# A change to a kernel

A Trainium2 kernel in raw Bass. Each change is traced through the code before it is run; then its result is given, and at the end why.

## The inputs

From the reference program:

~~~python
D_MODEL = 2048
BATCH = 1
SEQ = 256
DEPTH = 1
PLE_DIM = 256
A_HEADS = 16
A_KV_GROUPS = 4
A_REP = A_HEADS // A_KV_GROUPS
HEAD_DIM = 64
A_WIDTH = A_HEADS * HEAD_DIM
A_KV_WIDTH = A_KV_GROUPS * HEAD_DIM
CMP_LEN = 32
CMP_STRIDE = 16
CMP_RATIO = CMP_LEN // CMP_STRIDE
SEL_BLOCK = 64
SEL_TOP_N = 16
WINDOW = 512
Q_BLOCK = 128
FORCE_BONUS = 1000.0
B_WIDTH = D_MODEL // 2
B_GROUPS = 8
B_GROUP_DIM = B_WIDTH // B_GROUPS
B_CHUNK = 128
N_BRANCHES = 2
NEG = -1e30
EPS = 1e-6
IN_SPLITS = [A_WIDTH,
             6 * A_KV_WIDTH,
             3 * A_HEADS,
             A_WIDTH,
             2 * B_WIDTH,
             B_WIDTH,
             N_BRANCHES * D_MODEL]
IN_WIDTH = int(sum(IN_SPLITS))
SPLIT_IDX = [int(c) for c in np.cumsum(IN_SPLITS)[:-1]]
DEPTH_2 = 2
N_META = 16
GRID_W = 64
EPS_2 = 1e-5
N_EVEN = (DEPTH_2 + 1) // 2
N_ODD = DEPTH_2 // 2
SSD_HEAD_DIM = 64
SSD_WIDTH = D_MODEL
SSD_HEADS = SSD_WIDTH // SSD_HEAD_DIM
SSD_GROUPS = 8
SSD_STATE = 128
def setup_inputs(seed=0):
    out = dict(first_inputs(seed))
    for name, value in second_inputs(seed + 1).items():
        if name != "x":
            out[name + "_2"] = value
    return out
def setup_inputs(seed=0):
    import zlib
    import numpy as np
    out = dict(_drawn_inputs(seed))
    spreads = {}
    factors = {'cmp_pe_k': 8.0,
     'cmp_w1_k': 3.673,
     'cmp_w2_k': 3.627,
     'cmp_pe_v': 5.703,
     'ln_v_g': 7.526,
     'ln_v_b': 8.0,
     'sgu_b': 4.974,
     'e_norm_g_2': 3.155,
     'e_conv_b_2': 3.18,
     'e_ssd_norm_g_2': 4.87,
     'e_dw_b_2': 7.323,
     'e_ln_g_2': 8.0,
     'e_ln_b_2': 8.0,
     'o_norm_g_2': 8.0,
     'o_rpb_2': 8.0,
     'final_norm_g_2': 22.166,
     'e_D_2': 37.911}
    for name, (base, spread) in spreads.items():
        noise = np.random.default_rng([zlib.crc32(name.encode()), seed]).standard_normal(out[name].shape)
        drawn = base * np.exp(spread * noise) if base else spread * noise
        out[name] = __import__('jax').numpy.asarray(drawn.astype(out[name].dtype))
    for name, factor in factors.items():
        out[name] = (out[name] * factor).astype(out[name].dtype)
    return out
~~~

## The kernel

This version passes the check below. Parts that the changes do not touch are left out, as marked.

~~~python
from contextlib import ExitStack
import concourse.bass as bass
from concourse import mybir
F = mybir.dt.float32
R = mybir.dt.float32r
ALU = mybir.AluOpType
ACT = mybir.ActivationFunctionType
AX = mybir.AxisListType
ds = bass.ds
P = 128
D = 2048
DT = D // P
S1 = 256
META = 16
T2 = S1 + META
HD = 64
NEG = -1e30
UNITS = 32
HEADS, GROUPS = 16, 4
CMP_LEN, CMP_STRIDE = 32, 16
NC = S1 // CMP_STRIDE - 1
# ... lines 22 to 26 left out
SH, SG, SN = 32, 8, 128
K5, K31 = 5, 31
EPS2 = 1e-5
GRID = 64
# ... lines 31 to 48 left out
SEED = 3
# ... lines 50 to 57 left out
        self.name, self.its, self.chunks, self.pairs, self.c0, self.p0 = name, its, chunks, pairs, c0, p0
        self.end = c0 + chunks
        self.ppi = pairs // its if its else pairs
ST = {}
_c = _p = 0
for _n, _i, _k, _q in _STREAMS:
    ST[_n] = Stream(_n, _i, _k, _q, _c, _p)
# ... lines 65 to 69 left out
KIND = [n if n in NARROW or n == "ple" else "" for n in STREAM_OF]
_SPLITS = [("h1", 4), ("p", 1), ("oa1", 4), ("ob1", 4), ("merged", 4), ("x1", 4), ("h2", 4), ("h2s", 4), ("ya", 4),
           ("yb", 4), ("h3", 4), ("o3", 4)]
SPL = {}
_g = 0
for _n, _k in _SPLITS:
    SPL[_n] = (_g, _k)
    _g += _k
LO_ENGINE = {"kvc": "pool", "gg": "pool", "xs": "pool", "bc": "pool", "z2": "pool"}
LO = []
_done = {"dve": 0, "pool": 0}
for _n in STREAM_OF:
    for _h in range(2):
# ... lines 83 to 90 stand in the diff
        self.eng, self.sem, self.n = eng, sem, 0
    def do(self, ins):
        ins.then_inc(self.sem, 1)
        self.n += 1
    def sync(self, back=0):
        self.eng.wait_ge(self.sem, self.n - back)
def build(nc, A, out):
    with ExitStack() as ctx:
# ... lines 99 to 101 left out
        def S(name):
            if name not in sems:
                sems[name] = ctx.enter_context(nc.semaphore(name))
            return sems[name]
# ... lines 106 to 112 left out
        ident = sb("ident", [P, P])
        ones = sb("ones", [P, P])
        triF = sb("tri_f", [P, P])
        triB = sb("tri_b", [P, P])
# ... lines 117 to 122 left out
        Dcol = sb("d_cols", [P, DT])
        AN = 20352
        arena = sb("arena", [P, AN])
        ps = ctx.enter_context(nc.psum_tensor("ps", [P, 8, 512], F))
        def ar(off, *dims):
            n = 1
            for d in dims:
                n *= d
            assert off + n <= AN, (off, dims)
            v = arena[:, off:off + n]
            if len(dims) == 1:
                return v
            names = "abcd"[:len(dims)]
            kw = {names[i]: dims[i] for i in range(len(dims))}
            return v.rearrange(f"p ({' '.join(names)}) -> p {' '.join(names)}", **kw)
# ... lines 138 to 192 left out
        GU = ar(0, DT, T2)
        XBC = ar(4352, 32, T2)
        XS = ar(4352, DT, T2)
        ZB2 = ar(8704, DT, T2)
        q = 13056
# ... lines 198 to 222 stand in the diff
        KT = ar(0, DT, T2)
        VO = ar(4352, 3, D)
        QO = ar(10496, DT, S1)
        q = 14592
        BIAS = ar(q, 6, 2, T2)
# ... lines 228 to 237 left out
        bias_dram = nc.dram_tensor("bias_by_column", [SH, GRID, 7, GRID], F, kind="Internal").ap()
        cum_dram = nc.dram_tensor("cum_rows", [2 * SH, T2], F, kind="Internal").ap()
# ... lines 240 to 248 left out
        SRC = {"kvc": (W_in, AW, 0), "qa": (W_in, 0, 0), "qb": (W_in, AW // 2, 0),
# ... lines 250 to 280 left out
        def load_chunk(sp_eng, s, i, dst, src):
# ... lines 282 to 284 left out
            sp_eng.dma_start(dst, src).then_inc(landed[c % RING], 16)
        def load_stream(sp_eng, name, between=None):
            s = ST[name]
            w, col, row = SRC[name]
            per = s.chunks // s.pairs
            for i in range(s.chunks):
                r = row + 8 * (i % per)
                at = col + 256 * (i // per)
                load_chunk(sp_eng, s, i, wide[(s.c0 + i) % RING], w[:, r:r + 8, at:at + 256])
                if between is not None:
                    between(i)
        def split_hi(act, c, n):
            if c >= CHUNKS:
                return
            if n == 0:
                act.wait_ge(landed[c % RING], 16 * (c // RING + 1))
            if c >= 2:
                same = KIND[c] == KIND[c - 2]
                act.wait_ge(half_done, 2 * c + n - 3 if same else 2 * c - 2)
            nc.scalar.activation(half_view(whi[c % 2], c, n), half_view(raw[c % RING], c, n), ACT.Copy).then_inc(hi_ready, 1)
        def split_lo(eng, kind, c, n):
            if c >= CHUNKS or LO[2 * c + n][0] != kind:
                return
            own = nc.vector if kind == "dve" else nc.gpsimd
            eng.wait_ge(hi_ready, 2 * c + n + 1)
            own.tensor_tensor(half_view(wlo[c % 2], c, n), half_view(raw[c % RING], c, n), half_view(whi[c % 2], c, n).bitcast(F),
                              ALU.subtract).then_inc(lo_sem[kind], 1)
        def halves(eng, kind, c):
            for n in range(2):
                if kind == "act":
                    split_hi(eng, c, n)
                else:
                    split_lo(eng, kind, c, n)
# ... lines 318 to 332 left out
        def multiply(pe, s, i, n, NT, off=0, tile0=0, need=None):
            cpp = s.chunks // s.pairs
            c = s.c0 + i
            j = i // cpp
            b = 2 * ((s.p0 + j) % 2)
            if n == 0 and i % cpp == 0 and s.p0 + j >= 2:
                pe.wait_ge(acc_free, s.p0 + j - 1)
            lo_wait(pe, c, n)
            for k in range(8):
                t = tile0 + 8 * (i % cpp) + k
                if need is not None and n == 0 and j == 0:
                    g0, groups = SPL[need]
                    per = 8 * cpp // groups
                    if (t - tile0) % per == 0:
                        pe.wait_ge(ml_ready, g0 + (t - tile0) // per + 1)
                wh = hi8[c % 2][:, k, n * P:(n + 1) * P]
                wl = lo8[c % 2][:, k, n * P:(n + 1) * P]
                xh, xl = MH[:, t, off:off + NT], ML[:, t, off:off + NT]
                o = ps[:, b + n, 0:NT]
                nc.tensor.matmul(o, wh, xh, start=(i % cpp == 0 and k == 0), stop=False)
                nc.tensor.matmul(o, wh, xl, start=False, stop=False)
                mm = nc.tensor.matmul(o, wl, xh, start=False, stop=(i % cpp == cpp - 1 and k == 7))
            mm.then_inc(half_done, 1)
        def stream_pe(pe, name, NT=S1, off=0, tile0=0, need=None, lo=0, hi=None):
            s = ST[name]
            for i in range(lo, s.chunks if hi is None else hi):
                for n in range(2):
                    multiply(pe, s, i, n, NT, off, tile0, need)
# ... lines 361 to 377 left out
        def split_op_act(act, name, src, hi, per, free_at=0, only=None):
# ... lines 379 to 381 left out
            for g in range(n) if only is None else [only]:
                act.wait_ge(src_ready, g0 + g + 1)
                nc.scalar.activation(hi(g), src(g), ACT.Copy).then_inc(mh_ready, 1)
        def split_op_dve(dve, name, src, hi, lo, g):
            g0, n = SPL[name]
            dve.wait_ge(mh_ready, g0 + g + 1)
            nc.vector.tensor_tensor(lo(g), src(g), hi(g).bitcast(F), ALU.subtract).then_inc(ml_ready, 1)
# ... lines 389 to 391 left out
        def op(t, NT, n=4, tile0=0, off=0):
# ... lines 393 to 405 left out
        def lo_scaled(dve, name, src, row, g):
            g0, _ = SPL[name]
            dve.wait_ge(mh_ready, g0 + g + 1)
            for t in range(4 * g, 4 * g + 4):
                x = src(t)
                NT = x.shape[-1]
# ... lines 412 to 414 left out
        def square_pair(act, e, j, src):
            if j >= 3:
                act.wait_ge(sq_used, 7 * e + j - 2)
            nc.scalar.activation(SQZ[:, 0 if j == 0 else 1 + j % 2, :, 0:src.shape[-1]], src, ACT.Square).then_inc(sq_done, 1)
        def sum_pair(dve, e, j, NT):
# ... lines 420 to 422 left out
            nc.vector.tensor_tensor(SQZ[:, 0, :, 0:NT], SQZ[:, 0, :, 0:NT], SQZ[:, 1 + j % 2, :, 0:NT], ALU.add).then_inc(sq_used, 1)
# ... lines 424 to 430 left out
        def _(sp_eng):
            for tt in range(2):
                nc.sync.dma_start(xnat[:, tt], A["x"][0, P * tt:P * tt + P, :]).then_inc(S(f"x_landed_{tt}"), 16)
                if tt == 0:
                    nc.sync.dma_start(NGB, bass.AP(A["norm_g"].tensor, 0, [[0, P], [S1, 8], [1, S1]])).then_inc(S("norm_g_landed"), 16)
# ... lines 436 to 446 left out
            for n in ("upa", "upb", "out1", "pgate", "gv"):
                load_stream(sp_eng, n)
            s = ST["dt"]
            load_chunk(sp_eng, s, 0, raw[s.c0 % RING][:, 0:DT * 64].rearrange("p (t n) -> p t n", t=DT),
                       W_ein[:, :, E_DT:E_ZB])
            for n in ("gg", "xs", "bc"):
                load_stream(sp_eng, n)
            sp_eng.wait_ge(S("cum_rows_ready"), 2)
            for d in range(2):
# ... lines 456 to 469 stand in the diff
                sp_eng.wait_ge(S("bias_used"), max(0, 2 * (H // 2) - 4) + SEED)
                for r in range(2):
                    row = KH - 1 - r
                    src = bass.AP(bias_dram.tensor, H * (GRID * 7 * GRID) + row * GRID,
                                  [[7 * GRID, GRID], [-2 * GRID, 2], [1, KH * GRID]])
                    nc.sync.dma_start(BIAS[GRID * r:GRID * (r + 1), e, :, META:T2], src).then_inc(S(f"bias_landed_{e}"), 16)
            def bias_after(i):
                if i < 4:
                    load_bias(i)
                elif 4 <= i - 3 < SH:
                    load_bias(i - 3)
            s = ST["kq"]
            for i in range(s.chunks):
                r, at = 8 * (i % 2), 256 * (i // 4) + (D if i % 4 < 2 else 0)
# ... lines 484 to 486 left out
            def gain_row(i):
                if i == 0:
                    sp_eng.wait_ge(S("n_pv"), SH + SEED)
                    nc.sync.dma_start(FNG, bass.AP(A["final_norm_g_2"].tensor, 0, [[0, P], [1, D]])).then_inc(S("final_g_landed"), 16)
            load_stream(sp_eng, "o3", between=gain_row)
            for half in range(2):
                for tt in range(2):
                    cols = slice(1024 * half, 1024 * half + 1024)
                    sp_eng.wait_ge(S(("out_by_act", "out_by_dve")[tt]), half + 1)
                    nc.sync.dma_start(out[0, P * tt:P * tt + P, cols], onat[:, tt, cols]).then_inc(S("out_stored"), 16)
            sp_eng.wait_ge(S("out_stored"), 4 * 16)
        @block.gpsimd
        def _(pool):
            g = Steps(pool, S("pool_step"))
            def side(name):
                stream_side(pool, "pool", name)
# ... lines 503 to 521 left out
            for src, r, n in srcs:
                nc.gpsimd.dma_start(PR[r:r + n, :], src).then_inc(S("params_landed"), 16)
# ... lines 524 to 532 left out
            def load_w1(j):
# ... lines 534 to 537 left out
                for half in range(2):
# ... lines 539 to 541 left out
                    nc.gpsimd.dma_start(W2[j][o, HD * half:HD * (half + 1)], A[f"cmp_w2_{nm}"][0]).then_inc(S(f"w1_landed_{nm}"), 16)
# ... lines 543 to 587 left out
            for half in range(2):
                src = bass.AP(A["e_D_2"].tensor, half, [[0, HD], [2, DT]])
# ... lines 590 to 633 left out
        def _(act):
            a = Steps(act, S("act_step"))
            def side(name, evac=None, **kw):
                stream_side(act, "act", name, evac, **kw)
# ... lines 638 to 662 left out
            def hidden_copy(j):
                def extra(i):
# ... lines 665 to 826 left out
            nc.scalar.dma_start(dtb, bass.AP(A["e_dt_bias_2"].tensor, 0, [[0, P], [1, 2 * SH]])).then_inc(S("dt_params"), 16)
            nc.scalar.dma_start(alog, bass.AP(A["e_A_log_2"].tensor, 0, [[0, P], [1, 2 * SH]])).then_inc(S("dt_params"), 16)
# ... lines 829 to 835 left out
            def gg_sigmoid(i):
                if i == 1:
                    softplus_exp()
                if i % 2 == 1:
                    act.wait_ge(acc_free, ST["gg"].p0 + i // 2 + 1)
                    t_ = TMP[:, (ST["gg"].p0 + i // 2) % 2]
                    nc.scalar.activation(t_, t_, ACT.Sigmoid).then_inc(S("gg_sig"), 1)
            def softplus_exp():
                act.wait_ge(S("dtr_ready"), 1)
                act.wait_ge(S("dt_params"), 32)
                nc.scalar.activation(sp[1], sp[0], ACT.Abs).then_inc(S("sp_abs"), 1)
                act.wait_ge(S("sp_abs"), 1)
                nc.scalar.activation(sp[1], sp[1], ACT.Exp, scale=-1.0).then_inc(S("sp_exp"), 1)
                nc.scalar.activation(alog, alog, ACT.Exp).then_inc(S("sp_exp"), 1)
            def h2s_early(i):
# ... lines 851 to 857 stand in the diff
            act.wait_ge(acc_free, ST["bc"].p0)
            def silu_xs(j, par):
# ... lines 860 to 896 stand in the diff
                square_pair(act, 0, j, XS[:, 2 * j:2 * j + 2, :])
            def ya_hi(gq, free_at):
                hi_scaled(act, "ya", lambda t: XS[:, t, :], R_SSD, gq, free_at)
            def z2_pre(i):
                if i % 2 == 0 and i >= 4:
                    ya_square(i // 2 - 2)
                if i == 15:
                    ya_hi(0, ST["z2"].end - 1)
                    ya_hi(1, ST["z2"].end - 1)
# ... lines 906 to 909 left out
            def z2_evac(j, par):
                if j == 0:
                    act.wait_ge(S("y_used"), 2 * SG + SEED)
# ... lines 913 to 945 left out
            def h3_square(j):
                act.wait_ge(acc_free, ST["ob"].p0 + j + 1)
# ... lines 948 to 961 left out
            def vo_copies(tq):
                for kt in range(3):
# ... lines 964 to 966 left out
                    nc.scalar.activation(VO[0:n, kt, 512 * tq:512 * tq + 512], ps[0:n, 4 + i % 4, :],
                                         ACT.Copy).then_inc(S("vo_ready"), 1)
# ... lines 969 to 983 left out
            def pt_copies(U):
                act.wait_ge(S("n_ptpsum"), U + (1 + SEED))
                act.wait_ge(S("n_pv"), U + SEED)
                nc.scalar.activation(PT1, ps[:, 6, :].rearrange("p (e a n) -> p e a n", e=2, a=2), ACT.Copy)
                nc.scalar.activation(PT2[0:META], ps[0:META, 7, 0:S1].rearrange("p (e n) -> p e n", e=2), ACT.Copy).then_inc(S("n_pt"), 1)
# ... lines 989 to 1025 left out
            for half in range(2):
                o = onat[:, 0, 1024 * half:1024 * half + 1024]
                nc.scalar.activation(o, o, ACT.Copy, scale=small[:, 52:53]).then_inc(S("out_by_act"), 1)
        @block.vector
        def _(dve):
            v = Steps(dve, S("dve_step"))
            V = nc.vector
            def side(name, evac=None, **kw):
                stream_side(dve, "dve", name, evac, **kw)
            def one(name, chunks=1):
                for i in range(chunks):
                    halves(dve, "dve", ST[name].c0 + i + 2)
            def tl(j, base=0):
# ... lines 1039 to 1045 stand in the diff
                                       in0=xnat[:, tt, 512 * g_:512 * g_ + 512].rearrange("p (a n) -> p a n", a=2),
                                       scalar=rstd[:, 2 + tt:3 + tt], in1=NGB[:, 2 * g_:2 * g_ + 2, :],
                                       op0=ALU.mult, op1=ALU.mult)
                if tt:
                    ins.then_inc(src_ready, 1)
            def h1_lo(g_):
                dve.wait_ge(mh_ready, g_ + 1)
                V.tensor_tensor(op(ML, S1)(g_), h1_psum(g_), op(MH, S1)(g_).bitcast(F), ALU.subtract).then_inc(ml_ready, 1)
            for tt in range(2):
                dve.wait_ge(S("x_squared"), tt + 1)
                V.tensor_scalar(ms[:, 2 + tt:3 + tt], ms[:, tt:tt + 1], 1.0 / D, EPS1, ALU.mult, ALU.add).then_inc(S("factor_ms"), 1)
# ... lines 1057 to 1083 left out
            def blocks(j):
# ... lines 1085 to 1087 left out
                for half in range(2):
                    src = qkvT[:, 8 + 2 * j + half, :]
# ... lines 1090 to 1126 left out
            def swap_halves(br, t):
                src = qkvT[:, 12 + 4 * br + t, :]
# ... lines 1129 to 1157 left out
            def attn_soft(U):
                b, n, at = U % 2, P * (U % 4 // 2 + 1), P * (U % 4 // 2)
# ... lines 1160 to 1162 left out
                for h in range(2):
                    H = 2 * (U // 4) + h
# ... lines 1165 to 1180 left out
            def attn_take(U):
                i, qb = U // 4, U % 4 // 2
                dve.wait_ge(S("a_pv"), U + 1)
                at = P * (U % 4 // 2)
# ... lines 1185 to 1343 left out
            def r12(i):
# ... lines 1345 to 1347 left out
                V.scalar_tensor_tensor(out=rstd[:, META:T2], in0=ms[:, META:T2], scalar=D * EPS2, in1=ps[:, 4, S1:2 * S1],
                                       op0=ALU.mult, op1=ALU.add).then_inc(S("factor_ms"), 1)
# ... lines 1350 to 1394 left out
            def dt_bias():
# ... lines 1396 to 1401 left out
                dve.sem_inc(S("dtr_ready"), 1)
            def softplus():
                dve.wait_ge(S("sp_exp"), 2)
# ... lines 1405 to 1412 left out
                v.do(V.tensor_scalar(sp[4], sp[3], 1.0 / 19, None, ALU.mult))
                for k in range(8, 0, -1):
                    v.sync()
                    v.do(V.scalar_tensor_tensor(out=sp[4], in0=sp[4], scalar=1.0 / (2 * k + 1), in1=sp[3], op0=ALU.add, op1=ALU.mult))
                v.sync()
                v.do(V.scalar_tensor_tensor(out=sp[4], in0=sp[4], scalar=1.0, in1=sp[2], op0=ALU.add, op1=ALU.mult))
                v.do(V.tensor_scalar(sp[5], sp[0], 0.0, None, ALU.max))
                v.sync()
                v.do(V.scalar_tensor_tensor(out=dtN[:, :, :], in0=sp[4], scalar=2.0, in1=sp[5], op0=ALU.mult, op1=ALU.add))
# ... lines 1422 to 1427 stand in the diff
                x = GU[:, tile, :]
                acc = [ps[:, 6, 0:T2], ps[:, 7, 0:T2]]
                mid = K31 // 2
                def w(tap):
                    return PC[:, tile, R_DW + tap:R_DW + tap + 1]
# ... lines 1433 to 1440 left out
                for n in range(cuts[part], cuts[part + 1]):
                    d = taps[n] - mid
                    lo, hi = max(0, -d), T2 - max(0, d)
# ... lines 1444 to 1457 left out
            def gg_times(j):
                dve.wait_ge(S("gg_sig"), j + 1)
                d = GU[:, tl(j), :]
                V.tensor_tensor(d, d, TMP[:, (ST["gg"].p0 + j) % 2], ALU.mult).then_inc(S("tmp_used"), 1)
            def conv_gg(i):
# ... lines 1463 to 1468 left out
                for k in {2: (0,), 3: (1,), 4: (2, 3), 5: (4,), 6: (5, 6), 7: (7,), 8: (8, 9)}.get(i, (i + 1,) if 9 <= i < 15 else ()):
                    if k % 4 == 0:
                        dve.wait_ge(S("tmp_used"), TMPC["gg"] + k // 8 + 1)
# ... lines 1472 to 1474 left out
            def h2s_early(i):
# ... lines 1476 to 1483 left out
            dve.wait_ge(S("tmp_used"), TMPC["gg"] + 8)
# ... lines 1485 to 1487 left out
            def conv5(name, half):
                def evac(j, par):
                    def col(k, c):
# ... lines 1491 to 1495 left out
                    for tap in (0, 1, 3, 4):
                        d = tap - 2
                        lo, hi = max(0, -d), T2 - max(0, d)
                        for k in range(2):
                            last = tap == 4 and k == 1
                            v.sync(0 if last else 1)
                            ins = V.scalar_tensor_tensor(out=o[k][:, lo:hi], in0=x[k][:, lo + d:hi + d], scalar=col(k, R_CW + 2 * tap + half),
                                                         in1=o[k][:, lo:hi], op0=ALU.mult, op1=ALU.add)
                            if last:
                                ins.then_inc(acc_free, 1)
                            else:
                                v.do(ins)
# ... lines 1508 to 1515 stand in the diff
            v.sync()
            dve.sem_inc(S("conv31_state"), 1)
# ... lines 1518 to 1582 stand in the diff
                lo_scaled(dve, "ya", lambda t: XS[:, t, :], R_SSD, gq)
            def z2_times(j, par):
                times(XS, "z2", T2)(j, par)
                if j % 2 == 1:
                    dve.wait_ge(S("tmp_used"), TMPC["z2"] + j + 1)
                    dve.sem_inc(src_ready, 1)
# ... lines 1589 to 1602 left out
            def ya_scale():
                dve.wait_ge(sq_total, 1)
                V.tensor_scalar(YRS, ps[:, 4, 0:T2], 1.0 / D, EPS2, ALU.mult, ALU.add).then_inc(S("factor_ms"), 1)
# ... lines 1606 to 1608 left out
            def oa_add(j, par):
                V.tensor_tensor(YT, ps[:, pairof(par), 0:T2], YRS.unsqueeze(1).to_broadcast([P, 2, T2]), ALU.mult).then_inc(acc_free, 1)
                dve.wait_ge(acc_free, ST["oa"].p0 + j + 1)
# ... lines 1612 to 1615 left out
            def cf_half(g):
                dve.wait_ge(norm_sq, 4 * cf + g + 1)
                V.tensor_tensor(SQX[:, g % 2, 0:2, :], SQX[:, g % 2, 0:2, :], SQX[:, g % 2, 2:4, :],
                                ALU.add).then_inc(norm_half, 1)
            def cf_steps(i):
                if i == 0:
# ... lines 1622 to 1624 left out
                    dve.sem_inc(S("conv31_state"), 1)
# ... lines 1626 to 1630 left out
                if i in (1, 2):
                    for gq in (2 * i - 2, 2 * i - 1):
                        gu = op(GU, T2)(gq)
                        V.tensor_tensor(gu, gu, ms[:, :].unsqueeze(1).to_broadcast([P, 4, T2]), ALU.subtract).then_inc(S("cf_centred"), 1)
# ... lines 1635 to 1640 left out
                if i == 5:
                    dve.wait_ge(norm_sqfree, 4 * cf + 4)
                    V.tensor_scalar(ms[:, :], ps[:, 4, 0:T2], 1.0 / D, EPS2, ALU.mult, ALU.add).then_inc(norm_ms, 1)
# ... lines 1644 to 1729 left out
                V.tensor_copy(QO[:, G, P * qt:P * qt + P], ps[:, 7, S1 + P * qt:S1 + P * qt + P]).then_inc(S("n_acc"), 1)
# ... lines 1731 to 1764 left out
            def out_gain(j):
# ... lines 1766 to 1768 left out
                at = slice(S1 * j, S1 * j + S1)
# ... lines 1770 to 1786 left out
        def _(pe):
            T = nc.tensor
# ... lines 1789 to 1843 left out
            for qb in range(2):
                for h in range(HEADS):
                    o = HD * (h % 2)
                    at = (HEADS // 2 * qb + h // 2) * NC
# ... lines 1848 to 1895 left out
            def a_sums(U):
                i, qb, branch = U // 4, U % 4 // 2, U % 2
                G, at = i // 2, P * qb
# ... lines 1899 to 1914 left out
            for U in range(UNITS):
# ... lines 1916 to 1918 left out
                nxt, at = (zu, U + 1) if U + 1 < zu.chunks else (mg, 0)
# ... lines 1920 to 1974 left out
            for i in range(2):
# ... lines 1976 to 1978 left out
                for j in range(4):
                    pr = 4 * i + j
                    pe.wait_ge(acc_free, s.p0 + pr - 1)
# ... lines 1982 to 1991 left out
                    if j % 2 == 1:
                        pe.wait_ge(S("ple_psum"), pr + 1)
                        pe.sem_inc(half_done, 1)
# ... lines 1995 to 1999 left out
            T.matmul(ps[:, 5, 0:DT * META], ones[:, :], SQM.rearrange("p t c -> p (t c)"), start=True, stop=True).then_inc(S("x2_sums"), 1)
# ... lines 2001 to 2009 left out
            pe.wait_ge(acc_free, ST["gg"].p0)
# ... lines 2011 to 2015 left out
            pe.wait_ge(S("a_nat_ready"), 1)
            for d in range(2):
                for i in range(3):
                    n = P if i < 2 else META
                    mm = T.matmul(ps[0:SH, 4 + d, 0:T2], aN[0:n, i, SH * d:SH * d + SH], TRI[0:n, d, i, :], start=(i == 0), stop=(i == 2))
                mm.then_inc(S("cum_psum"), 1)
            stream_pe(pe, "xs", NT=T2, need="h2s")
            pe.wait_ge(S("cum_rows_ready"), 2)
            for d in range(2):
                for i in range(3):
                    n = P if i < 2 else META
                    mm = T.transpose(ps[0:n, 4, 64 * i + SH * d:64 * i + SH * d + SH], CF[0:SH, d, P * i:P * i + n], ident[0:SH, 0:SH])
# ... lines 2028 to 2065 stand in the diff
                if i == 0:
                    total_pe(pe, 0, 4, T2)
                if i == 1:
                    pe.wait_ge(S("conv31_state"), 2)
                    T.matmul(ps[:, 5, 0:T2], ones[:, :], CSUM[:, :], start=True, stop=True).then_inc(S("cf_sum"), 1)
                for g in {3: (0, 1), 5: (2, 3)}.get(i, ()):
                    pe.wait_ge(norm_half, 4 * cf + g + 1)
                    for t in range(2):
                        mm = T.matmul(ps[:, 4, 0:T2], ones[:, :], SQX[:, g % 2, t, :], start=(g == 0 and t == 0), stop=(g == 3 and t == 1))
# ... lines 2075 to 2093 left out
            def n_scores(U):
# ... lines 2095 to 2097 left out
                pe.wait_ge(S("bias_used"), U + SEED)
# ... lines 2099 to 2102 left out
            def n_transposes(U):
                b = U % 2
                pe.wait_ge(S("n_norm"), U + 1)
                pe.wait_ge(S("n_pt"), U + SEED)
                pe.wait_ge(S("n_acc"), U + SEED)
# ... lines 2108 to 2113 left out
            def n_sums(U):
                G, qt = U // 2, U % 2
                pe.wait_ge(S("n_pt"), U + (1 + SEED))
# ... lines 2117 to 2175 left out
~~~

## The check

Each version is built for the chip and then run in the instruction-level simulator with its race detector on. The run must end, and the outputs must be finite and agree with the reference within bounds. A version can fail by a data race, a semaphore race, a deadlock, NaN or inf, wrong values, a read of memory that it has not written, or a refusal by the build. The simulator fills memory that was never written with NaN and refuses most reads of bytes that still belong to an earlier tile.

## Change 1, to the kernel above

~~~diff
--- before.py
+++ after.py
@@ -83,8 +83,10 @@
         _who = LO_ENGINE.get(_n, "dve")
         _done[_who] += 1
         LO.append((_who, _done[_who]))
-SSD_COLS = [(0, 0, 0, T2, 0), (0, 1, P, T2, 272), (1, 0, 0, P, 416), (1, 1, 0, 2 * P, 544),
-            (0, 2, 2 * P, T2, 800), (1, 2, 0, T2, 816)]
+SSD_COLS = [(0, 0, 0, T2, 528), (0, 1, P, T2, 384), (1, 0, 0, P, 256), (1, 1, 0, 2 * P, 0),
+            (1, 2, 0, T2, 800), (0, 2, 2 * P, T2, 1072)]
+META_CUT = 512 - T2
+EXP_MAX = 1e30
 TMPC = {"gg": 0, "z2": 8}
 class Steps:
     def __init__(self, eng, sem):
@@ -198,25 +200,23 @@
         ROWS = ar(q, 2, 2, 2, T2)
         TRI = ar(q, 2, 3, T2)
         q += 2176
-        SEG = ar(q, 2, 1088)
+        SEG = [ar(q, 1088), ar(q + 1088, 1088), ar(19264, 1088)]
         q += 2176
         CBM = ar(q, 1088)
         q += 1088
-        XST = ar(q, 2, T2)
-        BS = ar(q + 2 * T2, T2)
-        q += 3 * T2
         XNAT = ar(q, 3, S1)
-        assert q + 768 <= AN
+        assert q + 768 <= 19264
         CSUM = sb("conv_sum", [P, T2])
         dtN = sb("dt_nat", [P, 3, 2 * SH])
+        LND = dtN
         cN = sb("cum_nat", [P, 3, 2 * SH])
+        LNB = cN
         sp = [ar(15240 + 192 * i, 3, 2 * SH) for i in range(6)]
         aN = ar(15240 + 192 * 6, 3, 2 * SH)
         alog = ar(15240 + 192 * 7, 2 * SH)
         dtb = ar(15240 + 192 * 7 + 64, 2 * SH)
         CF = ar(13056 + 4352, 2, T2)
         TMP = ar(16724, 2, 2, T2)
-        CS = ar(20080, T2)
         SQZ = ar(17812, 3, 2, T2)
         YRS = ar(19444, T2)
         YT = ar(13056, 2, T2)
@@ -456,14 +456,21 @@
                 nc.sync.dma_start(cum_dram[d * SH:(d + 1) * SH, :], CF[0:SH, d, :]).then_inc(S("cum_stored"), 16)
             sp_eng.wait_ge(S("cum_stored"), 32)
             sp_eng.wait_ge(S("tri_free"), 1)
-            def load_rows(G):
-                for hp in range(2):
-                    sp_eng.wait_ge(S("rows_used"), G * 4 + (2 * hp - 2 + SEED))
-                    src = bass.AP(cum_dram.tensor, G * (4 * T2) + hp * 2 * T2,
-                                  [[0, P], [SH * T2, 2], [T2, 2], [1, T2]])
-                    nc.sync.dma_start(ROWS[:, hp], src).then_inc(S(f"rows_landed_{hp}"), 16)
-            load_stream(sp_eng, "zb2", between=lambda i: load_rows(i // 2) if i % 2 else None)
-            for n in ("z2", "oa", "ob", "v"):
+            def load_rows(G, hp):
+                if G > 0:
+                    sp_eng.wait_ge(S("seg_exp"), 4 * G - 2 + 2 * hp)
+                src = bass.AP(cum_dram.tensor, G * (4 * T2) + hp * 2 * T2,
+                              [[0, P], [SH * T2, 2], [T2, 2], [1, T2]])
+                nc.sync.dma_start(ROWS[:, hp], src).then_inc(S(f"rows_landed_{hp}"), 16)
+            def rows_after(i):
+                if i == 0:
+                    load_rows(0, 0)
+                    load_rows(0, 1)
+                elif 5 <= i <= 18:
+                    load_rows((i - 3) // 2, (i + 1) % 2)
+            load_stream(sp_eng, "zb2", between=rows_after)
+            load_stream(sp_eng, "z2", between=lambda i: rows_after(ST["zb2"].chunks + i))
+            for n in ("oa", "ob", "v"):
                 load_stream(sp_eng, n)
             def load_bias(H):
                 e = H % 6
@@ -851,7 +858,12 @@
                 if i == 15:
                     for gq in range(2):
                         split_op_act(act, "h2s", op(H2S, T2), op(MH, T2), 4, ST["gg"].end - 1, only=gq)
-            side("gg", pre=h2s_early, extra=gg_sigmoid)
+            def gg_extra(i):
+                gg_sigmoid(i)
+                if i == 4:
+                    act.wait_ge(S("a_nat_ready"), 1)
+                    nc.scalar.activation(LND[:, :, :], sp[5], ACT.Ln).then_inc(S("sp_exp"), 1)
+            side("gg", pre=h2s_early, extra=gg_extra)
             for gq in range(2, 4):
                 split_op_act(act, "h2s", op(H2S, T2), op(MH, T2), 4, ST["gg"].end, only=gq)
             side("xs")
@@ -860,37 +872,47 @@
                 x = XS[:, 2 * j:2 * j + 2, :]
                 nc.scalar.activation(x, x, ACT.Silu).then_inc(S("xbc_ready"), 1)
             side("bc", silu_xs)
+            def seg_exp(n):
+                G, h = n // 4, n % 4
+                if h % 2 == 0:
+                    act.wait_ge(S(f"rows_landed_{h // 2}"), 16 * G + 16)
+                if n >= 3:
+                    act.wait_ge(S("y_psum"), n - 2 + SEED)
+                for d, st, lo, hi, at in SSD_COLS:
+                    m = P if st < 2 else META
+                    ins = nc.scalar.activation(SEG[n % 3][0:m, at:at + hi - lo], ROWS[0:m, h // 2, d, h % 2, lo:hi], ACT.Exp,
+                                               bias=LNB[0:m, st, SH * d + n:SH * d + n + 1])
+                ins.then_inc(S("seg_exp"), 1)
+            act.wait_ge(S("tri_free"), 1)
+            seg_exp(0)
+            seg_exp(1)
             act.wait_ge(acc_free, ST["zb2"].p0)
             for half in range(2):
                 bc = XBC[:, 16 + 8 * half:24 + 8 * half, :]
                 nc.scalar.activation(bc, bc, ACT.Silu).then_inc(S("xbc_ready"), 1)
-            act.wait_ge(S("xbc_ready"), 10)
             s = ST["zb2"]
             def zb2_to(G):
                 def evac(par):
                     dst = ZB2.rearrange("p (h i) n -> p i h n", h=2)[:, ds(G + 0, 1)].rearrange("p a h n -> p (a h) n")
                     nc.scalar.activation(dst, ps[:, pairof(par), 0:T2], ACT.Copy).then_inc(acc_free, 1)
                 return evac
-            for it in range(SG // 2):
-                for gg in range(2):
-                    G = 2 * it + gg
-                    nc.scalar.activation(BS, XBC[:, ds(G + 16, 1), :].rearrange("p a n -> p (a n)"), ACT.Copy)
-                    nc.scalar.activation(CS, XBC[:, ds(G + 24, 1), :].rearrange("p a n -> p (a n)"), ACT.Copy)
-                    nc.scalar.activation(XST, XS[:, ds(G * 2 + 0, 2), :], ACT.Copy).then_inc(S("staged"), 1)
+            for pr in range(2 * SG):
+                G = pr // 2
+                if pr > 0:
+                    seg_exp(2 * pr + 1)
+                split_hi(act, s.c0 + pr + 2, 0)
+                if pr % 2 == 0:
                     act.wait_ge(S("x_psum"), G + 1)
                     a.do(nc.scalar.activation(XNAT[:, 0:2, :], ps[:, 4, :].rearrange("p (a n) -> p a n", a=2), ACT.Copy))
                     a.do(nc.scalar.activation(XNAT[0:META, 2, :], ps[0:META, 5, 0:S1], ACT.Copy))
                     a.sync()
                     act.sem_inc(S("xnat_ready"), 1)
-                    for h in range(4):
-                        act.wait_ge(S("seg_ready"), G * 4 + (h + 1))
-                        nc.scalar.activation(SEG[:, h % 2, 0:800], SEG[:, h % 2, 0:800], ACT.Exp)
-                        nc.scalar.activation(SEG[0:META, h % 2, 800:1088], SEG[0:META, h % 2, 800:1088], ACT.Exp).then_inc(S("seg_exp"), 1)
-                        if h == 2:
-                            halves(act, "act", s.c0 + 2 * G + 2)
+                split_hi(act, s.c0 + pr + 2, 1)
+                if pr % 2 == 1:
                     pair_wait(act, s, G)
                     zb2_to(G)((s.p0 + G) % 2)
-                    halves(act, "act", s.c0 + 2 * G + 3)
+                if pr < 2 * SG - 1:
+                    seg_exp(2 * pr + 2)
             act.wait_ge(acc_free, ST["z2"].p0)
             def ya_square(j):
                 act.wait_ge(S("tmp_used"), TMPC["z2"] + j + 1)
@@ -1039,7 +1061,7 @@
                 return slice(base + 2 * j, base + 2 * j + 2)
             v.do(V.memset(small[:, :], 0.0))
             v.sync()
-            for n in ("n_acc", "rows_used"):
+            for n in ("n_acc",):
                 dve.sem_inc(S(n), SEED)
             def h1_scale(tt, g_):
                 ins = V.scalar_tensor_tensor(out=hnat[:, tt, 512 * g_:512 * g_ + 512].rearrange("p (a n) -> p a n", a=2),
@@ -1422,6 +1444,7 @@
                 v.sync()
                 v.do(V.scalar_tensor_tensor(out=aN, in0=dtN[:, :, :], scalar=-1.0, in1=alog.unsqueeze(1).to_broadcast([P, 3, 2 * SH]),
                                             op0=ALU.mult, op1=ALU.mult))
+                v.do(V.tensor_scalar(sp[5], dtN[:, :, :], 1e-38, None, ALU.max))
                 v.sync()
                 dve.sem_inc(S("a_nat_ready"), 1)
             def conv31(tile, part):
@@ -1508,8 +1531,9 @@
                 return evac
             side("xs", conv5("xs", 0), extra=conv_tile(4))
             dve.wait_ge(S("cn_psum"), 1)
-            v.do(V.tensor_copy(cN[:, 0:2, :], ps[:, 4, 0:128].rearrange("p (a n) -> p a n", a=2)))
-            v.do(V.tensor_copy(cN[0:META, 2, :], ps[0:META, 4, 128:192]))
+            dve.wait_ge(S("sp_exp"), 3)
+            v.do(V.tensor_tensor(LNB[:, 0:2, :], LND[:, 0:2, :], ps[:, 4, 0:128].rearrange("p (a n) -> p a n", a=2), ALU.subtract))
+            v.do(V.tensor_tensor(LNB[0:META, 2, :], LND[0:META, 2, :], ps[0:META, 4, 128:192], ALU.subtract))
             v.sync()
             dve.sem_inc(S("tri_free"), 1)
             side("bc", conv5("bc", 1), extra=conv_tile(8))
@@ -1518,65 +1542,49 @@
             dve.wait_ge(acc_free, ST["zb2"].p0)
             v.sync()
             dve.wait_ge(S("d_landed"), 32)
-            def seg(G, h):
-                b, hp = h % 2, h // 2
-                dve.wait_ge(S(f"rows_landed_{hp}"), G * 16 + 16)
-                dve.wait_ge(S("y_psum"), G * 4 + (h - 1 + SEED))
-                for i, (d, st, lo, hi, at) in enumerate(SSD_COLS):
+            def weigh(n):
+                dve.wait_ge(S("seg_exp"), n + 1)
+                for m, lo, hi in ((P, 0, 800), (META, 800, 1088)):
+                    sg = SEG[n % 3][0:m, lo:hi]
+                    ins = V.scalar_tensor_tensor(out=sg, in0=sg, scalar=EXP_MAX, in1=CBM[0:m, lo:hi], op0=ALU.min, op1=ALU.mult)
+                ins.then_inc(S("w_ready"), 1)
+            def y_tile(pr):
+                dve.wait_ge(S("y_psum"), 2 * pr + 2 + SEED)
+                xt = XS[:, pr, :]
+                V.scalar_tensor_tensor(out=xt, in0=xt, scalar=Dcol[:, pr:pr + 1], in1=ps[:, 4 + pr % 2, 0:T2],
+                                       op0=ALU.mult, op1=ALU.add).then_inc(S("y_used"), 1)
+            def masked_cb(G):
+                dve.wait_ge(S("cb_psum"), G + 1)
+                for d, st, lo, hi, at in SSD_COLS:
                     n = P if st < 2 else META
-                    ins = V.tensor_scalar(SEG[0:n, b, at:at + hi - lo], ROWS[0:n, hp, d, h % 2, lo:hi],
-                                          cN[0:n, st, ds(G * 4 + (SH * d + h), 1)], 0.0, ALU.subtract, ALU.min)
-                ins.then_inc(S("seg_ready"), 1)
-            def weigh(G, h, cols=SSD_COLS):
-                b = h % 2
-                if cols[0] == SSD_COLS[0]:
-                    dve.wait_ge(S("seg_exp"), G * 4 + (h + 1))
-                    dve.sem_inc(S("rows_used"), 1)
-                for i, (d, st, lo, hi, at) in enumerate(cols):
-                    n = P if st < 2 else META
-                    sg = SEG[0:n, b, at:at + hi - lo]
-                    ins = V.scalar_tensor_tensor(out=sg, in0=sg, scalar=dtN[0:n, st, ds(G * 4 + (SH * d + h), 1)],
-                                                 in1=CBM[0:n, at:at + hi - lo], op0=ALU.mult, op1=ALU.mult)
-                if cols[-1] == SSD_COLS[-1]:
-                    ins.then_inc(S("w_ready"), 1)
-            def y_tile(G, k):
-                dve.wait_ge(S("y_psum"), G * 4 + (2 * k + 2 + SEED))
-                t = ds(G * 2 + k, 1)
-                xt = XS[:, t, :].rearrange("p a n -> p (a n)")
-                V.scalar_tensor_tensor(out=xt, in0=xt, scalar=Dcol[:, t], in1=ps[:, 4 + k, 0:T2],
-                                       op0=ALU.mult, op1=ALU.add).then_inc(S("y_used"), 1)
-            dve.wait_ge(S("xbc_ready"), 10)
-            for it in range(SG // 2):
-                for gg in range(2):
-                    G = 2 * it + gg
-                    seg(G, 0)
-                    seg(G, 1)
-                    def masked_cb(cols):
-                        for d, st, lo, hi, at in cols:
-                            n = P if st < 2 else META
-                            dlo, dn = P * st, n
-                            src = ps[0:n, (6, 7, 5)[st], :]
-                            m = (triF, triB)[d]
-                            if hi - lo > dn:
-                                rest = (lo + dn, hi) if d == 0 else (lo, dlo)
-                                V.tensor_copy(CBM[0:n, at + rest[0] - lo:at + rest[1] - lo], src[:, rest[0]:rest[1]])
-                            v.do(V.tensor_tensor(CBM[0:n, at + dlo - lo:at + dlo - lo + dn], src[:, dlo:dlo + dn], m[0:n, 0:dn], ALU.mult))
-                        v.sync()
-                    dve.wait_ge(S("cb_psum"), G * 2 + 1)
-                    masked_cb(SSD_COLS[0:4])
-                    weigh(G, 0, SSD_COLS[0:4])
-                    dve.wait_ge(S("cb_psum"), G * 2 + 2)
-                    masked_cb(SSD_COLS[4:6])
-                    weigh(G, 0, SSD_COLS[4:6])
-                    weigh(G, 1)
-                    seg(G, 2)
-                    seg(G, 3)
-                    halves(dve, "dve", ST["zb2"].c0 + 2 * G + 2)
-                    weigh(G, 2)
-                    weigh(G, 3)
-                    y_tile(G, 0)
-                    y_tile(G, 1)
-                    halves(dve, "dve", ST["zb2"].c0 + 2 * G + 3)
+                    m = (triF, triB)[d]
+                    src, o = ps[0:n, 6 + min(st, 1), :], 0
+                    if st == 2:
+                        o = T2 - META_CUT
+                        if d == 1:
+                            v.do(V.tensor_copy(CBM[0:n, at:at + META_CUT], ps[0:n, 6, T2:T2 + META_CUT]))
+                            v.do(V.tensor_copy(CBM[0:n, at + META_CUT:at + 2 * P], src[:, o + META_CUT:o + 2 * P]))
+                    elif hi - lo > n:
+                        r = (lo + n, hi) if d == 0 else (lo, P * st)
+                        v.do(V.tensor_copy(CBM[0:n, at + r[0] - lo:at + r[1] - lo], src[:, r[0]:r[1]]))
+                    dlo = P * st
+                    v.do(V.tensor_tensor(CBM[0:n, at + dlo - lo:at + dlo - lo + n], src[:, o + dlo:o + dlo + n], m[0:n, 0:n], ALU.mult))
+                v.sync()
+            dve.wait_ge(S("rows_landed_0"), 16)
+            masked_cb(0)
+            weigh(0)
+            for pr in range(2 * SG):
+                G = pr // 2
+                if pr > 0:
+                    y_tile(pr - 1)
+                split_lo(dve, "dve", ST["zb2"].c0 + pr + 2, 0)
+                weigh(2 * pr + 1)
+                if pr % 2 == 1 and G + 1 < SG:
+                    masked_cb(G + 1)
+                split_lo(dve, "dve", ST["zb2"].c0 + pr + 2, 1)
+                if pr < 2 * SG - 1:
+                    weigh(2 * pr + 2)
+            y_tile(2 * SG - 1)
             dve.wait_ge(S("y_used"), 2 * SG + SEED)
             V.memset(TAB[0:SH], 0.0).then_inc(S("tab_zeroed"), 1)
             def ya_lo(gq):
@@ -2028,38 +2036,51 @@
             mm.then_inc(S("cn_psum"), 1)
             stream_pe(pe, "bc", NT=T2)
             s = ST["zb2"]
-            for it in range(SG // 2):
-                for gg in range(2):
-                    G = 2 * it + gg
-                    multiply(pe, s, 2 * G, 0, T2)
-                    pe.wait_ge(S("staged"), G + 1)
-                    if G == 0:
-                        pe.wait_ge(S("conv31_state"), 1)
-                    def cb(i):
-                        n = P if i < 2 else META
-                        return T.matmul(ps[0:n, (6, 7, 5)[i], 0:T2], BS[:, P * i:P * i + n], CS, start=True, stop=True)
-                    cb(0)
-                    cb(1).then_inc(S("cb_psum"), 1)
-                    pe.wait_ge(S("y_used"), G * 2 + SEED)
-                    for i in range(3):
-                        n = P if i < 2 else META
-                        for k in range(2):
-                            o = ps[0:n, 4, 256 * i + P * k:256 * i + P * k + P] if i < 2 else ps[0:n, 5, P * k:P * k + P]
-                            mm = T.transpose(o, XST[:, k, P * i:P * i + n], ident[:, :])
-                    mm.then_inc(S("x_psum"), 1)
+            def beside(i, n):
+                if i < s.chunks:
+                    multiply(pe, s, i, n, T2)
+                else:
+                    multiply(pe, ST["z2"], 0, n, T2)
+            def cb_sums(G):
+                bt, ct = XBC[:, 16 + G, :], XBC[:, 24 + G, :]
+                for i in range(2):
+                    T.matmul(ps[:, 6 + i, 0:T2], bt[:, P * i:P * i + P], ct, start=True, stop=True)
+                T.matmul(ps[0:META, 6, T2:T2 + META_CUT], bt[:, 2 * P:T2], ct[:, 0:META_CUT], start=True, stop=True)
+                T.matmul(ps[0:META, 7, T2:2 * T2 - META_CUT], bt[:, 2 * P:T2], ct[:, META_CUT:T2], start=True, stop=True).then_inc(S("cb_psum"), 1)
+            def x_turned(G):
+                pe.wait_ge(S("y_used"), G * 2 + SEED)
+                for i in range(3):
+                    n = P if i < 2 else META
+                    for k in range(2):
+                        o = ps[0:n, 4, 256 * i + P * k:256 * i + P * k + P] if i < 2 else ps[0:n, 5, P * k:P * k + P]
+                        mm = T.transpose(o, XS[:, 2 * G + k, P * i:P * i + n], ident[:, :])
+                mm.then_inc(S("x_psum"), 1)
+            multiply(pe, s, 0, 0, T2)
+            pe.wait_ge(S("xbc_ready"), 10)
+            pe.wait_ge(S("conv31_state"), 1)
+            cb_sums(0)
+            for pr in range(2 * SG):
+                G = pr // 2
+                multiply(pe, s, pr, 1, T2)
+                if pr % 2 == 0:
+                    x_turned(G)
+                beside(pr + 1, 0)
+                if pr % 2 == 0:
                     pe.wait_ge(S("xnat_ready"), G + 1)
-                    cb(2).then_inc(S("cb_psum"), 1)
-                    for h in range(4):
-                        for i in {0: (1,), 2: (2, 3)}.get(h, ()):
-                            multiply(pe, s, 2 * G + i // 2, i % 2, T2)
-                        pe.wait_ge(S("w_ready"), G * 4 + (h + 1))
-                        o = HD * (h % 2)
-                        for i, (d, st, lo, hi, at) in enumerate(SSD_COLS):
-                            n = P if st < 2 else META
-                            mm = T.matmul(ps[o:o + HD, 4 + h // 2, lo:hi], XNAT[0:n, st, HD * h:HD * h + HD], SEG[0:n, h % 2, at:at + hi - lo],
-                                          start=(i == 0), stop=(i == len(SSD_COLS) - 1))
-                        mm.then_inc(S("y_psum"), 1)
-            stream_pe(pe, "z2", NT=T2)
+                elif G + 1 < SG:
+                    cb_sums(G + 1)
+                pe.wait_ge(S("w_ready"), 2 * pr + 2)
+                for i, (d, st, lo, hi, at) in enumerate(SSD_COLS):
+                    n = P if st < 2 else META
+                    for b in range(2):
+                        h = 2 * (pr % 2) + b
+                        mm = T.matmul(ps[HD * b:HD * b + HD, 4 + pr % 2, lo:hi], XNAT[0:n, st, HD * h:HD * h + HD],
+                                      SEG[(2 * pr + b) % 3][0:n, at:at + hi - lo],
+                                      start=(i == 0), stop=(i == len(SSD_COLS) - 1))
+                        if i == len(SSD_COLS) - 1:
+                            mm.then_inc(S("y_psum"), 1)
+            multiply(pe, ST["z2"], 0, 1, T2)
+            stream_pe(pe, "z2", NT=T2, lo=1)
             cf = NORM["cf"]
             for i in range(ST["oa"].chunks):
                 stream_pe(pe, "oa", NT=T2, need="ya", lo=i, hi=i + 1)
~~~

### Trace

1. Hunks in order.
 - `SSD_COLS` gets new offsets; `META_CUT` = 512-272 = 240; `EXP_MAX` is added.
 - The arena gets three SEG buffers at 15232, 16320 and 19264. CBM stays at 17408 and XNAT moves to 18496. XST, BS and CS go. `LND` aliases dtN and `LNB` aliases cN.
 - SP: `load_rows` is per half, gated on `seg_exp`, and spread over zb2 and z2.
 - ACT: Ln at gg i==4; `seg_exp(n)` with a bias operand; staging copies dropped; the loop runs over 16 pairs `pr`.
 - DVE: the `rows_used` seed is dropped; a floor goes into sp[5]; LNB is formed; `weigh`, `masked_cb` and `y_tile` are rewritten.
 - PE: `cb_sums` in banks 6 and 7, `x_turned` in 4 and 5, two heads per pass, z2 chunk 0 pulled forward.

2. Column map. The blocks are 528..800, 384..528, 256..384, 0..256, 800..1072 and 1072..1088: disjoint, 1088 in all. The two `weigh` spans (128 partitions 0:800, 16 partitions 800:1088) cover exactly what `seg_exp` writes.

3. Space. ROWS runs 13056..15232, SEG 15232..17408, CBM 17408..18496, XNAT 18496..19264, SEG[2] 19264..20352 = AN. The assert holds with equality. Growth outside the arena is none.

4. Ln. `sp[5]` is rewritten after the `v.sync()` that completes its reader (the dtN op). A second `v.sync()` precedes `a_nat_ready`, and ACT waits for that before writing dtN, whose DVE readers are then done. `sp_exp` goes 2 to 3 only after `a_nat_ready`, so the earlier wait for 2 cannot be met by it. 1e-38 is subnormal; if it were flushed, Ln would give -inf and the exponential 0, still harmless. Could ACT stall at i==4 for ever? The line placing `softplus()` in the DVE loop is left out; ACT has fed it `sp_exp` at i==1, so no printed line makes a cycle.

5. LNB. DVE waits for `cn_psum` and `sp_exp` 3, and takes one PSUM operand per op. Bias column `SH * d + n` equals the old `G*4 + SH*d + h`. `tri_free` follows a `v.sync()`, and ACT waits for `tri_free` before `seg_exp(0)`.

6. Early SEG writes. SEG[0] and SEG[1] overlay sp, aN, alog, dtb and part of TMP. aN is consumed by the PE sums behind `cum_rows_ready`. The gg use of TMP ends before DVE passes `tmp_used` 8, which precedes `tri_free`. CF (17408..17952) lies under CBM, not under these SEGs; DVE waits `rows_landed_0` 16 before `masked_cb(0)`, which follows SP's `cum_stored` 32, and `cn_psum` covers the transposes.

7. Rows. i=0 loads (0,0) and (0,1); i=5 gives (1,0), i=6 (1,1), i=18 (7,1). The wait at i is `seg_exp` >= 2i-8: half 0 of G-1 is read by head 4G-3, count 4G-2, and half 1 by count 4G. SP order: chunk pr+2 stands behind the wait 2(pr+1)-8 = 2pr-6, while ACT has count 2pr+2 when it needs that chunk. The load for `seg_exp(4G)` stands behind chunk 2G+3; ACT and DVE finish chunk 2G+1 without that exponential, so a ring of two slots or more suffices.

8. SEG reuse. `seg_exp(n)` waits `y_psum` n-2+SEED, that is head n-3 finished, the last user of slot n%3. At n=3 it needs head 0; at n=31, head 28. PE increments per head in order 2pr, 2pr+1.

9. CB. Bank 6 holds 0:272 plus 16 partitions at 272:512; bank 7 holds 0:272 plus 272:304. A later start clears bits but not data, as the Trainium skill's PSUM page says, and no group here accumulates. For st=2, column c>=240 is at c+32: `o` = 32. Copies 0:240, 240:256 and masked 256:272 match. `cb_sums(G+1)` at pr=2G+1 overwrites the banks after PE passed `w_ready` 4G+2, and `weigh(4G+1)` follows `masked_cb(G)` with its `v.sync()`. `masked_cb(G+1)` rewrites CBM right after `weigh(4G+3)` read it, with no `v.sync()` between. That is write after read on one strict FIFO engine, where the VectorE page has the next op start after the pipe empties; its warning concerns reads after writes. Later reads of CBM follow the `v.sync()`.

10. Dropped staging. ZB2 tile G and 8+G lie exactly on XBC tiles 16+G and 24+G. Does `zb2_to(G)` destroy B and C while PE reads them? `cb_sums(G)` is issued in pr=2G-1 (or before the loop for G=0), ahead of `multiply(2G+1, 1)`, whose completion `pair_wait` requires. MATMULs complete in program order on PE, so B and C are consumed. XS tile pr is rewritten by `y_tile(pr)` only after `y_psum`, later on PE than its transpose. The removed `xbc_ready` waits survive as PE's wait for 10.

11. Banks 4 and 5. `x_turned(G)` waits `y_used` 2G+SEED; `y_tile(2G-1)` comes first in DVE trip 2G. The y matmuls wait `xnat_ready`. Heads b=0 and 1 write partitions 0..63 and 64..127, separate quadrants, so interleaved starts do not clear each other. The first block (0,0) covers all 272 columns.

12. Cycles. Trip pr: ACT `seg_exp(2pr+1)` needs PE trip pr-1. `split_hi(pr+2, 0)` needs `multiply(pr, 0)`, issued in trip pr-1, and half 1 needs the start of trip pr. DVE `split_lo` follows; PE needs lo of chunk pr+1, made in DVE trip pr-1. At pr=15 `beside(16, 0)` needs acc_free for pairs through 6, freed at ACT pr=13, and pool's lo, which needs only hi. `stream_pe` then starts z2 at lo=1: each half is multiplied once, in order.

13. Numbers. The upper clamp on the exponent is gone; masked corners may overflow to inf inside SEG. `op0=ALU.min` with 1e30 makes them finite before the multiply by zero. Unmasked places have non-positive decay exponents plus ln dt. LNB rounding adds about an ulp of the cumulative sum, which the sums already carry.

14. After the loop, TMP and SQZ writes in z2 wait on `y_used` 16+SEED or on DVE work behind `y_tile(15)`, which waits for all heads.

15. No fault follows from the printed lines. The riskiest new access is PE reading B and C in place under ZB2, closed by `pair_wait` behind `multiply(2G+1, 1)`. Remaining doubt lies in the transient inf and the unseen place of `softplus()`. The forecast is a pass.

Verdict before the run: it passes the check (chance of passing: 80 in 100).

### Result

The version produced NaN or inf.

~~~text
NonfiniteError: dt.float32@arena_set+13056:[[20352, 128], [1, 272]]_acted has 4278 nonfinite elements, 12.287454044117647%
~~~

## Trying a fix

Step 13 found this and wrongly excused it: arena offset 13056 with 128 by 272 is `seg_exp(0)` reading head 0's `ROWS`, and its Exp yields the 4278 infinities before `weigh` can apply `EXP_MAX`. The exponent must be bounded before Exp.

~~~diff
--- before.py
+++ after.py
@@ -211,5 +211,4 @@
         LND = dtN
         cN = sb("cum_nat", [P, 3, 2 * SH])
-        LNB = cN
         sp = [ar(15240 + 192 * i, 3, 2 * SH) for i in range(6)]
         aN = ar(15240 + 192 * 6, 3, 2 * SH)
@@ -881,6 +880,12 @@
                 for d, st, lo, hi, at in SSD_COLS:
                     m = P if st < 2 else META
-                    ins = nc.scalar.activation(SEG[n % 3][0:m, at:at + hi - lo], ROWS[0:m, h // 2, d, h % 2, lo:hi], ACT.Exp,
-                                               bias=LNB[0:m, st, SH * d + n:SH * d + n + 1])
+                    ins = nc.scalar.activation(SEG[n % 3][0:m, at:at + hi - lo], ROWS[0:m, h // 2, d, h % 2, lo:hi], ACT.Relu,
+                                               scale=-1.0, bias=cN[0:m, st, SH * d + n:SH * d + n + 1])
+                a.do(ins)
+                a.sync()
+                for d, st, lo, hi, at in SSD_COLS:
+                    m = P if st < 2 else META
+                    sg = SEG[n % 3][0:m, at:at + hi - lo]
+                    ins = nc.scalar.activation(sg, sg, ACT.Exp, scale=-1.0, bias=LND[0:m, st, SH * d + n:SH * d + n + 1])
                 ins.then_inc(S("seg_exp"), 1)
             act.wait_ge(S("tri_free"), 1)
@@ -1533,6 +1538,6 @@
             dve.wait_ge(S("cn_psum"), 1)
             dve.wait_ge(S("sp_exp"), 3)
-            v.do(V.tensor_tensor(LNB[:, 0:2, :], LND[:, 0:2, :], ps[:, 4, 0:128].rearrange("p (a n) -> p a n", a=2), ALU.subtract))
-            v.do(V.tensor_tensor(LNB[0:META, 2, :], LND[0:META, 2, :], ps[0:META, 4, 128:192], ALU.subtract))
+            v.do(V.tensor_copy(cN[:, 0:2, :], ps[:, 4, 0:128].rearrange("p (a n) -> p a n", a=2)))
+            v.do(V.tensor_copy(cN[0:META, 2, :], ps[0:META, 4, 128:192]))
             v.sync()
             dve.sem_inc(S("tri_free"), 1)
~~~

Relu of `cN` minus `ROWS` is never negative, so Exp sees at most ln dt and masked corners stay finite; kept places are unchanged. Both passes run on ACT, joined by `a.sync()`, and `seg_exp` is still raised last, so row loads and `weigh` keep their order. `LND` remains covered through `tri_free`. New risks are the in-place second pass and one more `act_step` count per head; a fault hidden behind the first exponential could still appear. Chance of passing: 80 in 100.

The patched version failed with a data race.

~~~text
RaceCondition: Single-core race (core 0)
WRITE(arena) without proper synchronization with prior op READ(arena) which is DVE instruction #1412, but this WRITE is only synchronized with DVE instructions through #1406.
Prior Instruction I-7349 : DVE TensorScalarPtr wait:S[seg_exp]>=4 out=[dt.float32@arena_set+15232:[[20352, 128], [1, 800]]] in=[dt.float32@arena_set+15232:[[20352, 128], [1, 800]], 1000000000000000000000000000000, dt.float32@arena_set+17408:[[20352, 128], [1, 800]]] op0=AluOpType.min reverse0=False op1=AluOpType.mult reverse1=False apply_transpose=False is_tensor_scalar_addr=False is_scalar_tensor_tensor=True is_tensor_tensor_scan=False negate_second_output=False 
Current Instruction I-7352 : DVE TensorCopy wait:S[cb_psum]>=2 out=[dt.float32@arena_set+18064:[[20352, 128], [1, 144]]] in=[dt.float32@ps_set+3200:[[4096, 128], [1, 144]]]  update:S[dve_step]++1
~~~

### A second try, on top of the first

The first fault is gone, since `seg_exp(0)` now passes, and another that it hid shows. The prior instruction, waiting for `seg_exp` 4, is the 128-partition half of `weigh(3)`: it works in `SEG[0]` at 15232 and reads `CBM` 17408..18208. The current one, waiting for `cb_psum` 2, is the first copy of `masked_cb(1)`, writing 144 columns at 17408 + 528 + 128 = 18064. Both stand in DVE trip `pr` = 1 with no completed wait between them that covers `weigh(3)`, so DVE order is known only through #1406, not #1412. Step 9 wrongly trusted the queue for this write after read. The rewritten loop of the change set it off. DVE must wait until `weigh(4G+3)` is complete. `w_ready` counts it already: 2 * pr + 2 at that place. The same wait serves every group.

~~~diff
--- before.py
+++ after.py
@@ -1586,4 +1586,5 @@
                 weigh(2 * pr + 1)
                 if pr % 2 == 1 and G + 1 < SG:
+                    dve.wait_ge(S("w_ready"), 2 * pr + 2)
                     masked_cb(G + 1)
                 split_lo(dve, "dve", ST["zb2"].c0 + pr + 2, 1)
~~~

`weigh(n)` raises `w_ready` to n + 1 on its last operation, so the wait for 2 * pr + 2 covers both spans of `weigh(2pr+1)` before `CBM` is rewritten. DVE waits only for its own earlier work, so no cycle arises, and later raises come after the wait. The last group is followed by `y_tile(15)`, whose `y_psum` wait covers the final reads. What remains is an unseen overlap in later groups or in z2, or a value outside its bound. Chance of passing: 82 in 100.

The patched version passed the check.

The pass confirms the two patches together: `cN` minus `ROWS` is bounded before Exp, and `w_ready` orders reads of `CBM` before its rewrite. The version was not run on a chip. The first message names the row block of `d` = 0 that every head with `n % 4` = 0 reads; that it was `seg_exp(0)`, as the first try says, is inferred. Both faults are cured. Given up are the combined `LNB` bias and the single ACT pass per block, which is now Relu, `a.sync()` and Exp. `op0=ALU.min` with `EXP_MAX` stays in `weigh`, although nothing printed needs it any more.

## Why change 1 failed

First fault. The rule comes from the first message: an activation result must be finite, even where the next instruction would clip it. In the block that the message names (`d` = 0), at columns t below the source position s, the difference of the cumulative sums is positive, so fp32 exp can overflow there; for `d` = 1 the side is mirrored. Before the change, `seg` had `ALU.subtract, ALU.min` with 0.0 in front of Exp.

Second fault. The race detector asks for a completed wait or an explicit drain between a read and a later overwrite of the same bytes when both stand on DVE. The Trainium skill's VectorE page also says that a next op that is not held starts earlier. Before the change, `y_tile(G, 1)` waited for `y_psum` of head 3 ahead of the next group's `masked_cb`, and PE raises that count only after `w_ready` of the same head. The new loop leaves `y_tile(pr)` to the next trip, behind `masked_cb(G + 1)`, so that cover was lost.

On a chip, the code suggests no harm: inf would be cut to 1e30 and multiplied by CBM's exact zeros. This is likely, not run.

The trace in hindsight. Step 13 went wrong. It saw that "masked corners may overflow to inf inside SEG" and closed this with `op0=ALU.min`. It assumed that only what reaches the multiply counts. The check's wording, outputs "must be finite", left intermediates open, but its list of failures names "NaN or inf" without limiting that to outputs. The removed clamp in the old `seg` also pointed there.

Step 4 reasoned the same way about -inf from Ln, calling it harmless. The patched version keeps the 1e-38 floor and passed, so that did not bite.

Step 9 also went wrong. It saw the rewrite of CBM with no `v.sync()` between and closed it on FIFO order and an emptied pipe. The second run refused exactly this write after read. A question to ask of such a rewrite is which completed wait covers the last read.

To carry over. When a clamp moves from before an exponential to after it, bound the exponent over the masked elements too, because this simulator rejects a nonfinite activation result even if the next instruction would clip it. When a loop is reordered, also find the completed wait or explicit drain that covers each write after read, even on one engine.
